# Query-key score matmuls of both attention branches: second pass cut to 64 rows and reordered

A Trainium2 kernel in Tile, reviewed for correctness before it was run.

## The reference

~~~python
import math
import jax, jax.numpy as jnp
from jax import lax
import numpy as np
D_MODEL = 1024
BATCH = 1
SEQ = 1024
DEPTH = 1
DA_HEADS = 4
DA_HEAD_DIM = 64
DA_Q_BLOCK = 128
SW_HEADS = 8
SW_KV_HEADS = 2
SW_HEAD_DIM = 64
SW_WINDOW = 128
D_FF = 2816
CONV_WIDTH = 3
EPS = 1e-6
NEG_INF = -1e30
N_BRANCHES = 2
DA_QK_WIDTH = DA_HEADS * 2 * DA_HEAD_DIM
DA_V_WIDTH = DA_HEADS * 2 * DA_HEAD_DIM
SW_Q_WIDTH = SW_HEADS * SW_HEAD_DIM
SW_KV_WIDTH = SW_KV_HEADS * SW_HEAD_DIM
IN_SPLITS = (DA_QK_WIDTH, DA_QK_WIDTH, DA_V_WIDTH, SW_Q_WIDTH, SW_KV_WIDTH, SW_KV_WIDTH, D_MODEL, D_MODEL)
IN_COLS = 3 * DA_QK_WIDTH + SW_Q_WIDTH + 2 * SW_KV_WIDTH + N_BRANCHES * D_MODEL
kernel_name = "hybrid_diffattn_swa_sinks_convffn"
def rmsnorm(x, w):
    xf = x.astype(jnp.float32)
    y = xf * lax.rsqrt(jnp.mean(xf * xf, axis=-1, keepdims=True) + EPS)
    return (y * w.astype(jnp.float32)).astype(x.dtype)
def alibi_slopes(n_heads):
    h = jnp.arange(1, n_heads + 1, dtype=jnp.float32)
    return jnp.exp2(-8.0 * h / n_heads)
def split_cols(proj):
    idx = []
    acc = 0
    for w in IN_SPLITS[:-1]:
        acc += w
        idx.append(acc)
    return jnp.split(proj, idx, axis=-1)
def diff_attention(q, k, v, lam, lam_init, subln_w):
    B, S, _ = q.shape
    H, d = DA_HEADS, DA_HEAD_DIM
    nb = S // DA_Q_BLOCK
    q = q.reshape(B, S, H, 2, d)
    k = k.reshape(B, S, H, 2, d)
    v = v.reshape(B, S, H, 2 * d)
    slopes = alibi_slopes(H)
    qb = jnp.moveaxis(q.reshape(B, nb, DA_Q_BLOCK, H, 2, d), 1, 0)
    key_pos = jnp.arange(S)
    scale = d ** -0.5
    def block(args):
        q_blk, i = args
        s = jnp.einsum('bqhcd,bshcd->bhcqs', q_blk, k, preferred_element_type=jnp.float32) * scale
        q_pos = i * DA_Q_BLOCK + jnp.arange(DA_Q_BLOCK)
        dist = q_pos[:, None] - key_pos[None, :]
        logits = s - slopes[:, None, None, None] * dist.astype(jnp.float32)
        logits = jnp.where(dist >= 0, logits, NEG_INF)
        p = jax.nn.softmax(logits, axis=-1)
        a = p[:, :, 0] - lam * p[:, :, 1]
        return jnp.einsum('bhqs,bshe->bqhe', a.astype(v.dtype), v)
    o = lax.map(block, (qb, jnp.arange(nb)))
    o = jnp.moveaxis(o, 0, 1).reshape(B, S, H, 2 * d)
    o = rmsnorm(o, subln_w) * (1.0 - lam_init)
    return o.reshape(B, S, H * 2 * d)
def sliding_window_attention(q, k, v, sinks):
    B, S, _ = q.shape
    W, KVH, d = SW_WINDOW, SW_KV_HEADS, SW_HEAD_DIM
    G = SW_HEADS // KVH
    nb = S // W
    qb = q.reshape(B, nb, W, KVH, G, d)
    def windows(t):
        tb = t.reshape(B, nb, W, KVH, d)
        tpad = jnp.concatenate([jnp.zeros_like(tb[:, :1]), tb], axis=1)
        return jnp.concatenate([tpad[:, :-1], tpad[:, 1:]], axis=2)
    kw, vw = windows(k), windows(v)
    s = jnp.einsum('bnqkgd,bnskd->bnkgqs', qb, kw, preferred_element_type=jnp.float32) * (d ** -0.5)
    q_loc = jnp.arange(W) + W
    k_loc = jnp.arange(2 * W)
    dist = q_loc[:, None] - k_loc[None, :]
    key_abs = jnp.arange(nb)[:, None] * W + k_loc[None, :] - W
    valid = ((dist >= 0) & (dist < W))[None, :, :] & (key_abs >= 0)[:, None, :]
    slopes = alibi_slopes(SW_HEADS).reshape(KVH, G)
    logits = s - slopes[:, :, None, None] * dist.astype(jnp.float32)
    logits = jnp.where(valid[None, :, None, None], logits, NEG_INF)
    sink = jnp.broadcast_to(sinks.astype(jnp.float32).reshape(KVH, G, 1, 1), logits.shape[:-1] + (1,))
    p = jax.nn.softmax(jnp.concatenate([logits, sink], axis=-1), axis=-1)[..., :-1]
    o = jnp.einsum('bnkgqs,bnskd->bnqkgd', p.astype(v.dtype), vw)
    return o.reshape(B, S, KVH * G * d)
def conv_ffn(xn, w_up, conv_w, conv_b, w_down):
    S = xn.shape[1]
    u = xn @ w_up
    upad = jnp.pad(u, ((0, 0), (CONV_WIDTH - 1, 0), (0, 0)))
    c = conv_b
    for j in range(CONV_WIDTH):
        c = c + upad[:, j:j + S] * conv_w[j]
    gate, val = jnp.split(c, 2, axis=-1)
    return (jax.nn.silu(gate) * val) @ w_down
def setup_inputs(seed: int = 0) -> dict:
    key = jax.random.key(seed)
    ks = jax.random.split(key, 18)
    f32 = jnp.float32
    nrm = lambda k, shape, s: jax.random.normal(k, shape, f32) * s
    return {
        "x": nrm(ks[0], (BATCH, SEQ, D_MODEL), 1.0),
        "norm_mix_w": 1.0 + nrm(ks[1], (DEPTH, D_MODEL), 0.02),
        "w_in": nrm(ks[2], (DEPTH, D_MODEL, IN_COLS), D_MODEL ** -0.5),
        "lambda_q1": nrm(ks[3], (DEPTH, DA_HEAD_DIM), 0.1),
        "lambda_k1": nrm(ks[4], (DEPTH, DA_HEAD_DIM), 0.1),
        "lambda_q2": nrm(ks[5], (DEPTH, DA_HEAD_DIM), 0.1),
        "lambda_k2": nrm(ks[6], (DEPTH, DA_HEAD_DIM), 0.1),
        "subln_w": 1.0 + nrm(ks[7], (DEPTH, 2 * DA_HEAD_DIM), 0.02),
        "sinks": nrm(ks[8], (DEPTH, SW_HEADS), 0.5),
        "w_br_da": nrm(ks[9], (DEPTH, DA_V_WIDTH, D_MODEL), DA_V_WIDTH ** -0.5),
        "w_br_sw": nrm(ks[10], (DEPTH, SW_Q_WIDTH, D_MODEL), SW_Q_WIDTH ** -0.5),
        "w_mix_out": nrm(ks[11], (DEPTH, D_MODEL, D_MODEL), D_MODEL ** -0.5),
        "norm_ffn_w": 1.0 + nrm(ks[12], (DEPTH, D_MODEL), 0.02),
        "w_up": nrm(ks[13], (DEPTH, D_MODEL, 2 * D_FF), D_MODEL ** -0.5),
        "conv_w": nrm(ks[14], (DEPTH, CONV_WIDTH, 2 * D_FF), CONV_WIDTH ** -0.5),
        "conv_b": nrm(ks[15], (DEPTH, 2 * D_FF), 0.02),
        "w_down": nrm(ks[16], (DEPTH, D_FF, D_MODEL), D_FF ** -0.5),
        "norm_final_w": 1.0 + nrm(ks[17], (D_MODEL,), 0.02),
    }
def reference(x, norm_mix_w, w_in, lambda_q1, lambda_k1, lambda_q2, lambda_k2, subln_w, sinks,
              w_br_da, w_br_sw, w_mix_out, norm_ffn_w, w_up, conv_w, conv_b, w_down, norm_final_w):
    for l in range(DEPTH):
        lam_init = 0.8 - 0.6 * math.exp(-0.3 * l)
        xn = rmsnorm(x, norm_mix_w[l])
        proj = xn @ w_in[l]
        da_q, da_k, da_v, sw_q, sw_k, sw_v, g_da, g_sw = split_cols(proj)
        lam = (jnp.exp(jnp.sum(lambda_q1[l].astype(jnp.float32) * lambda_k1[l].astype(jnp.float32)))
               - jnp.exp(jnp.sum(lambda_q2[l].astype(jnp.float32) * lambda_k2[l].astype(jnp.float32)))
               + lam_init)
        y_da = diff_attention(da_q, da_k, da_v, lam, lam_init, subln_w[l])
        y_sw = sliding_window_attention(sw_q, sw_k, sw_v, sinks[l])
        merged = jax.nn.sigmoid(g_da) * (y_da @ w_br_da[l]) + jax.nn.sigmoid(g_sw) * (y_sw @ w_br_sw[l])
        x = x + merged @ w_mix_out[l]
        xn = rmsnorm(x, norm_ffn_w[l])
        x = x + conv_ffn(xn, w_up[l], conv_w[l], conv_b[l], w_down[l])
    return rmsnorm(x, norm_final_w)
_drawn_inputs = setup_inputs
def setup_inputs(seed=0):
    import zlib
    import numpy as np
    out = dict(_drawn_inputs(seed))
    spreads = {}
    factors = {'norm_mix_w': 3.219,
     'lambda_q1': 4.548,
     'lambda_k1': 3.298,
     'lambda_q2': 64.0,
     'subln_w': 6.116,
     'sinks': 32.133,
     'norm_ffn_w': 4.194,
     'conv_b': 4.136,
     'norm_final_w': 8.241}
    for name, (base, spread) in spreads.items():
        noise = np.random.default_rng([zlib.crc32(name.encode()), seed]).standard_normal(out[name].shape)
        drawn = base * np.exp(spread * noise) if base else spread * noise
        out[name] = __import__('jax').numpy.asarray(drawn.astype(out[name].dtype))
    for name, factor in factors.items():
        out[name] = (out[name] * factor).astype(out[name].dtype)
    return out
~~~

## The kernel before

This version passed the check below.

Parts that the change does not touch are left out, as marked.

~~~python
import math
from contextlib import ExitStack, nullcontext
import numpy as np
import concourse.bass as bass
import concourse.tile as tile
from concourse import mybir
from concourse.masks import make_identity
F32 = mybir.dt.float32
F32R = mybir.dt.float32r
AF = mybir.ActivationFunctionType
ALU = mybir.AluOpType
PSUM = bass.MemoryType.PSUM
DRAM = bass.MemoryType.DRAM
P = 128
D = 1024
T = 1024
KC = D // P
NB = T // P
H2 = 512
DFF = 2816
NF = DFF // P
EPS = 1e-6
RAW = 3
HP, HPB, HR = 19, 9, 9
STORE = (1,9)
DEFER = (4,8)
N1 = 6
N2 = N1 + 8
LPAD, RPAD = 288, 480
HOLD = 1
LAM_INIT = 0.2
HALVES = ((2,), (0, 0, 0, 0, 1, 1, 0, 0), (0, 0, 0, 0, 1, 0, 0, 1), (0, 0, 0, 0, 1, 0, 1, 0), (0, 0, 0, 1, 1, 0, 1, 0), (1, 0, 0, 1, 0, 1, 1, 0), (1, 0, 1, 1, 0, 0, 1, 0), (3,))
NEGMASK = 1e30
C_NM, C_NF, C_NO, C_CB, C_CW, C_SUB, C_QS, C_SINK, C_LAM = 0, 8, 16, 24, 68, 200, 201, 205, 213
NVEC = C_LAM + 256
class Trunk:
# ... lines 37 to 49 left out
    def tl(self, pool, shape, tag, dt=F32, **kw):
        return pool.tile(shape, dt, tag=tag, name=self.name(tag), **kw)
# ... lines 52 to 54 left out
    def ahead(self, n):
        while len(self.wq) < n and self.wsrc and (self.wsrc[0][1] != "pair" or self.uw):
            src, nk, *eng = self.wsrc.pop(0)
            if nk == "sums":
                self.sums = self.split_pair(*self.sum_pair(src, True, "sl"), 1, 3)
            elif nk == "rest":
                self.sums["A22"] = self.load_w(src[1][:, 4:8], 4)
# ... lines 62 to 74 left out
    def sum_pair(self, src, first=False, idle=None):
# ... lines 76 to 83 left out
        if self.behind is not None:
            self.tc.add_manual_dep(i.ins, self.behind.ins.name, mybir.DependencyInfo(mybir.DependencyClass.Sync, mybir.DependencyReason.DATA), reason="operands first")
# ... lines 86 to 150 left out
    def mm3_both(self, ps, w, act, kcs=range(KC), late=(), o=0):
        kcs = list(kcs)
        early = [k for k in kcs if k not in late]
        if early:
            for hf in range(2):
                self.mm3(ps[:, hf * H2:(hf + 1) * H2], w, act, hf, early, True, not late, o)
        if late:
            self.low_last([ps[:, hf * H2:(hf + 1) * H2] for hf in range(2)], w, act, range(2), late, not early, o)
    def low_last(self, pss, w, act, halves, kcs, first, o=0):
        nc = self.nc
        wh, wl = w
        for n, kc in enumerate(kcs):
            for ps, hf in zip(pss, halves):
                ah, _ = act(kc, hf)
                nc.tensor.matmul(ps, wh[:, kc + o, :], ah, start=first and n == 0, stop=False)
                nc.tensor.matmul(ps, wl[:, kc + o, :], ah, start=False, stop=False)
        for n, kc in enumerate(kcs):
            for ps, hf in zip(pss, halves):
                nc.tensor.matmul(ps, wh[:, kc + o, :], act(kc, hf)[1], start=False, stop=n == len(kcs) - 1)
    def mm3(self, ps, w, act, half, kcs=range(KC), first=True, last=True, o=0):
        nc = self.nc
        wh, wl = w
        kcs = list(kcs)
        for n, kc in enumerate(kcs):
            ah, al = act(kc, half)
            nc.tensor.matmul(ps, wh[:, kc + o, :], ah, start=first and n == 0, stop=False)
            nc.tensor.matmul(ps, wh[:, kc + o, :], al, start=False, stop=False)
            nc.tensor.matmul(ps, wl[:, kc + o, :], ah, start=False, stop=last and n == len(kcs) - 1)
    def col_sums(self, ps, sqs, n, c0):
        for b in range(n):
            for k, sq in enumerate(sqs):
                self.nc.tensor.matmul(ps[:, c0 + b:c0 + b + 1], sq[:, b * P:(b + 1) * P], self.ones,
                                      start=k == 0, stop=k == len(sqs) - 1)
    def rstd_cols(self, ssq_ps, n, width):
# ... lines 185 to 193 left out
    def spread(self, ps, rs, b0, n=4):
        for b in range(n):
            self.nc.tensor.transpose(ps[:, b * P:(b + 1) * P], rs[:, b0 + b:b0 + b + 1].to_broadcast([P, P]), self.ident)
    def run(self):
        nc, tc = self.nc, self.tc
        with ExitStack() as ctx:
            for side, n in (("left", LPAD), ("right", RPAD)):
                pad = ctx.enter_context(tc.tile_pool(name=f"pad_{side}", bufs=1, side=side))
                pad.tile([P, n // 4], F32, name=f"pad_{side}_t")
            self.cp = ctx.enter_context(tc.tile_pool(name="cp", bufs=1))
            self.st = ctx.enter_context(tc.tile_pool(name="st", bufs=4))
            self.dp = ctx.enter_context(tc.tile_pool(name="dp", bufs=1, space=DRAM))
            self.ident = self.cp.tile([P, P], F32, name="ident")
            make_identity(nc, self.ident)
            self.ones = self.cp.tile([P, 1], F32, name="ones")
            nc.gpsimd.memset(self.ones, 1.0)
            self.mhalf = self.cp.tile([P, 8], F32, name="mhalf")
            nc.gpsimd.memset(self.mhalf, -0.5)
            self.vecs = self.cp.tile([P, NVEC], F32, name="vecs")
            warm = self.cp.tile([P, 1], F32, name="warm")
            nc.scalar.activation(warm, self.ones, AF.Exp)
            nc.scalar.dma_start(self.vecs, self.vecs_d)
            self.rstd = self.cp.tile([P, T], F32, name="rstd")
            self.gd = self.dp.tile([16, P, T], F32, name="gd")
            self.x2d = self.dp.tile([8, P, T], F32, name="x2d")
            self.hd = self.dp.tile([NF, P, T], F32, name="hd")
            self.sd = self.dp.tile([4, P, KC, P], F32, name="sd")
            self.yd = self.dp.tile([8, P, T], F32, name="yd")
            self.wp = ctx.enter_context(tc.tile_pool(name="wp", bufs=2))
            self.qd = self.dp.tile([18, 2, P, T], F32, name="qd")
            self.xctx = ExitStack()
            self.xp = self.xctx.enter_context(tc.tile_pool(name="xp", bufs=1, side="right", reuse_waits="tile"))
# ... lines 226 to 228 left out
            self.psS = self.pctx.enter_context(tc.tile_pool(name="psS", bufs=2, space=PSUM, reuse_waits="tile"))
            self.psG = self.pctx.enter_context(tc.tile_pool(name="psG", bufs=2, space=PSUM, reuse_waits="tile"))
            self.psT = self.pctx.enter_context(tc.tile_pool(name="psT", bufs=2, space=PSUM, reuse_waits="tile"))
            gctx = ExitStack()
            self.gpool = gctx.enter_context(tc.tile_pool(name="gp", bufs=2, reuse_waits="tile"))
            self.attention()
            self.rest(gctx)
    def plan(self):
# ... lines 237 to 257 left out
        src += [(self.w_dn[m, :, N1:N1 + 8, :], 8) for m in range(4)]
        src += [(pairs[0], "rest")] + [(p, "pair", True, 1) for p in pairs[1:]]
        src += [((self.w_dn[m, :, N2:, :], self.w_dn[m + 4, :, N2:, :]), "second", m) for m in range(4)]
        src += [(self.sd[m], 8) if m < 2 else (self.sd[m], "idle") for m in range(4)]
        self.wsrc, self.wq, self.deep = src, [], False
    def project(self):
        nc, tc = self.nc, self.tc
        self.xh = [self.xp.tile([P, T], F32R, name=f"xh{k}") for k in range(KC)]
        self.xl = [self.xp.tile([P, T], F32R, name=f"xl{k}") for k in range(KC)]
        self.xact = lambda kc, hf: (self.xh[kc][:, hf * H2:(hf + 1) * H2], self.xl[kc][:, hf * H2:(hf + 1) * H2])
        with ExitStack() as ctx:
            e = ctx.enter_context
            psA = self.psT = e(tc.tile_pool(name="psA", bufs=8, space=PSUM, reuse_waits="tile"))
            tx = e(tc.tile_pool(name="tx", bufs=1, side="right", reuse_waits="tile"))
            self.uw = e(tc.tile_pool(name="uwa", bufs=2, reuse_waits="tile"))
            self.sfp = e(tc.tile_pool(name="sfa", bufs=2, reuse_waits="tile")), "sf"
            ts = [[[tx.tile([P, T], F32R, name=f"t{n}{p}{k}") for p in "hl"] for n in ("13", "42")] for k in range(4)]
            acc = self.rstd
            rows = [k + 4 * i for k in range(4) for i in range(2)]
            xr, ws = {}, []
            bank = lambda: self.tl(psA, [P, H2], "t")
            ps = [[bank() for _ in range(2)] for _ in range(3)]
            def blocks(n, kcs):
                wh, wl = ws[n]
                for kc in kcs:
                    for hf in range(2):
                        xh, xl = self.xact(kc, hf)
                        nc.tensor.matmul(ps[n][hf], wh[:, kc, :], xh, start=kc == 0, stop=False)
                        nc.tensor.matmul(ps[n][hf], wh[:, kc, :], xl, start=False, stop=False)
                        nc.tensor.matmul(ps[n][hf], wl[:, kc, :], xh, start=False, stop=kc == rows[-1])
            def diffs(k):
                (a, a2), (b, b2) = ([xr[r][:, hf * H2:(hf + 1) * H2] for hf in range(2)] for r in (k, k + 4))
# ... lines 290 to 297 left out
            with tc.tile_pool(name="xrp", bufs=6, reuse_waits="tile") as xrp:
                def load(kc, cuts=((0, T),)):
                    x = xr[kc] = self.tl(xrp, [P, T], "xr")
                    for a, b in cuts:
                        nc.sync.dma_start(x[:, a:b], self.xT[kc, :, a:b])
                        if not ws:
# ... lines 304 to 308 left out
                def square(kc):
                    x = xr[kc]
                    if kc == rows[0]:
                        nc.scalar.activation(acc, x, AF.Square)
                    else:
# ... lines 314 to 317 left out
                wcol = lambda kc: self.vecs[:, C_NM + kc:C_NM + kc + 1]
                for i, kc in enumerate(rows[:6]):
                    load(kc, ((0, H2), (H2, T)) if i == 0 else ((0, T),))
                    if i in (1, 3):
                        ws.append(self.load_w(*self.wsrc.pop(0), pool=(self.uw, "sh", "sl") if i == 3 else None))
                        blocks(len(ws) - 1, rows[:i + 1])
                for kc in rows[:2]:
                    square(kc)
                diffs(0)
                for kc in rows[6:]:
                    load(kc)
                for kc in rows[2:]:
                    square(kc)
                ssq = bank()
# ... lines 332 to 335 left out
                for hf in range(2):
                    self.mm3(pg[0], wg, self.xact, 0, *((range(5), True, False), (range(5, KC), False, True))[hf])
                    self.spread(ssq, rs, hf * 4)
                    nc.vector.tensor_copy(self.rstd[:, hf * H2:(hf + 1) * H2], ssq)
                parts(0)
                for k in range(1, 4):
                    if k == 3:
                        us = [self.tl(xrp, [P, T], "xr") for _ in range(3)]
                        for hf in range(2):
                            for u, hv in zip(us, ps):
                                cols = slice(hf * H2, (hf + 1) * H2)
                                nc.vector.tensor_tensor(u[:, cols], hv[hf], self.rstd[:, cols], ALU.mult)
                    diffs(k)
# ... lines 349 to 359 left out
            tp = e(tc.tile_pool(name="tpa", bufs=1, reuse_waits="tile"))
            self.w22 = e(tc.tile_pool(name="w22a", bufs=1, reuse_waits="tile"))
# ... lines 362 to 419 left out
    def attention(self):
        nc, tc = self.nc, self.tc
        with ExitStack() as ctx:
            e = ctx.enter_context
            self.ap = e(tc.tile_pool(name="ap", bufs=1, side="right", reuse_waits="tile"))
            self.fpool = e(tc.tile_pool(name="fyp", bufs=1, side="right", reuse_waits="tile"))
            ap = self.ap
            lt = self.tl(self.gpool, [P, 64], "g", bufs=2)
            ls = self.st.tile([P, 4], F32, name="ls")
# ... lines 429 to 433 left out
            self.neglam = self.cp.tile([P, 1], F32, name="neglam")
            nc.vector.tensor_tensor(self.neglam, ls[:, 3:4], ls[:, 2:3], ALU.subtract)
            nc.vector.tensor_scalar(self.neglam, self.neglam, LAM_INIT, None, ALU.subtract)
            self.nsink = self.cp.tile([P, 8], F32, name="nsink")
            nc.vector.tensor_scalar(self.nsink, self.vecs[:, C_SINK:C_SINK + 8], -1.0, None, ALU.mult)
            self.subw = self.cp.tile([P, 1], F32, name="subw")
            nc.vector.tensor_scalar(self.subw, self.vecs[:, C_SUB:C_SUB + 1], 1.0 - LAM_INIT, None, ALU.mult)
            self.bias = ap.tile([P, T + 256], F32, name="bias")
# ... lines 442 to 488 left out
    def q_stacks(self, u):
        r = []
        for m in ((u,), (12, 13), (14, 15))[max(u - 3, 0)]:
            for c in range(2):
                a, b = slice(c * 64, c * 64 + 64), slice(64 - c * 64, 128 - c * 64)
                s = self.tl(self.ap, [P, T], "u", F32R, bufs=11)
                for part, to in enumerate((a, b)):
                    self.nc.sync.dma_start(s[to].bitcast(F32), self.qd[m, part, a])
                r.append(s)
        return r
    def k_stack(self, m, c):
        r = []
        for part in range(2):
            t = self.tl(self.ap, [P, T], "u", F32R, bufs=11)
            for to in range(2):
                self.nc.sync.dma_start(t[64 * to:64 * to + 64].bitcast(F32), self.qd[m, part, c * 64:c * 64 + 64])
            r.append(t)
        return r
    def kv_stacks(self, u):
        return [self.k_stack(4 + u, c) for c in range(2)] if u < 4 else self.k_stack(16, u - 4)
    def v32(self, m):
        v = self.tl(self.fpool, [P, T], "f", bufs=2)
        self.nc.sync.dma_start(v, self.qd[m, 0])
        return v
    def v_parts(self, u):
        nc = self.nc
        v32 = self.v32(8 + u)
        vh = self.tl(self.ap, [P, NB, P], "v", F32R, bufs=3)
        vl = self.tl(self.ap, [P, NB, P], "v", F32R, bufs=3)
        for b0 in (0, 4):
            ps = self.tl(self.psT, [P, 4, P], "t")
            for b in range(4):
                nc.tensor.transpose(ps[:, b, :], v32[:, (b0 + b) * P:(b0 + b + 1) * P], self.ident)
            nc.scalar.copy(vh[:, b0:b0 + 4, :], ps)
            nc.vector.tensor_tensor(vl[:, b0:b0 + 4, :], ps, vh[:, b0:b0 + 4, :].bitcast(F32), ALU.subtract)
        self.vhl = (vh, vl)
    def da_at(self, r):
        t = {}
        for g in range((2 * r + 2 + 3) // 4):
            for part in range(2):
                t[g, part] = self.tl(self.ap, [P, 4, 256], "aT", F32R, bufs=5)
        for part in range(2):
            j = 2 * r + 1
            self.nc.gpsimd.memset(t[j // 4, part][:, j % 4, 0:P].bitcast(F32), 0.0)
        return t
    def da_step(self, h, i, st, aT):
        nc, ap = self.nc, self.ap
        q, k = st
        slope = 4.0 ** -(h + 1)
        w = (i + 1) * P
        lo = P if w == 640 else 0
        cuts = ((0, 256),) if i == 0 else ((0, w),) if w <= H2 else ((0, H2 - lo), (H2 - lo, w))
        pr = []
        for c in range(2):
            sc = self.tl(self.psS, [P, T], "sc")
            qs = q[c][:, i * P:(i + 1) * P]
            for part in range(2):
                for n0, n1 in cuts:
                    nc.tensor.matmul(sc[:, lo + n0:lo + n1], qs, k[c][part][:, n0:n1], start=part == 0, stop=part == 1)
            L = self.tl(ap, [P, T], "L", bufs=4)
            s = self.tl(self.st, [P, 4], "sm", bufs=8)
            o = 896 - i * P
            nc.vector.tensor_tensor_reduce(L[:, :w], sc[:, lo:lo + w], self.bias[:, o:o + w], slope, 3e38, ALU.add, ALU.min, s[:, 0:1])
            nc.scalar.activation(L[:, :w], L[:, :w], AF.Exp, bias=s[:, 0:1], scale=-1.0, accum_out=s[:, 1:2] if c else self.s0[:, i:i + 1])
            pr.append(L)
        nc.vector.reciprocal(s[:, 2:3], s[:, 1:2])
        nc.vector.tensor_scalar(s[:, 3:4], self.s0[:, i:i + 1], s[:, 2:3], self.neglam, ALU.mult, ALU.mult)
        nc.vector.scalar_tensor_tensor(pr[0][:, :w], pr[1][:, :w], s[:, 3:4], pr[0][:, :w], ALU.mult, ALU.add)
        qo = (i % 2) * P
        for j0 in range(0, i + 1, 4):
            nj = min(4, i + 1 - j0)
            ps = self.tl(self.psT, [P, 4, P], "t")
            for j in range(nj):
                nc.tensor.transpose(ps[:, j, :], pr[0][:, (j0 + j) * P:(j0 + j + 1) * P], self.ident)
            hi, lo = aT[j0 // 4, 0], aT[j0 // 4, 1]
            nc.scalar.copy(hi[:, :nj, qo:qo + P], ps[:, :nj, :])
            nc.vector.tensor_tensor(lo[:, :nj, qo:qo + P], ps[:, :nj, :], hi[:, :nj, qo:qo + P].bitcast(F32), ALU.subtract)
    def da_av(self, h, r, aT, y):
        nc = self.nc
        vh, vl = self.vhl
        ps = self.tl(self.psT, [P, H2], "t")
        nj = 2 * r + 2
        for j in range(nj):
            hi, lo = aT[j // 4, 0][:, j % 4, :], aT[j // 4, 1][:, j % 4, :]
            nc.tensor.matmul(ps[:, :256], vh[:, j, :], hi, start=j == 0, stop=False)
            nc.tensor.matmul(ps[:, :256], vh[:, j, :], lo, start=False, stop=False)
            nc.tensor.matmul(ps[:, :256], vl[:, j, :], hi, start=False, stop=j == nj - 1)
        nc.scalar.copy(y[:, r * 256:(r + 1) * 256], ps[:, :256])
    def da_norm(self, h, y):
        nc, ap = self.nc, self.ap
        sqs, s0 = [], self.s0
        for hf in range(2):
            sqs.append(self.tl(ap, [P, H2], "sq", bufs=1))
            nc.scalar.activation(sqs[hf], y[:, hf * H2:(hf + 1) * H2], AF.Square)
            if hf == 0:
# ... lines 584 to 587 left out
            self.col_sums(ssq, sqs[1:], 4, 4)
            r0, t = (self.tl(self.st, [P, NB], n, bufs=2) for n in ("r0", "r2"))
            nc.vector.reciprocal(r0, s0)
            nc.vector.tensor_tensor(t, r0, r0, ALU.mult)
            nc.vector.tensor_tensor(t, t, ssq[:, :NB], ALU.mult)
            rs = self.rstd_cols(t, 8, P)
            nc.gpsimd.tensor_tensor(rs, rs, r0, ALU.mult)
            box.append(rs)
        def half(hf):
            ps = self.tl(self.psT, [P, H2], "t")
            self.spread(ps, box[0], hf * 4)
            yy = y[:, hf * H2:(hf + 1) * H2]
            nc.vector.scalar_tensor_tensor(yy, yy, self.subw, ps, ALU.mult, ALU.mult)
            if hf == 1:
                self.store(self.yd[h], y)
        return [sums, lambda: half(0), lambda: half(1)]
    def sw_v(self, v32):
        nc = self.nc
        self.vsw = [self.tl(self.ap, [P, 4, 2, 2, 64], "v", F32R, bufs=3) for _ in range(2)]
        for n, t in enumerate(self.vsw):
            ps = self.tl(self.psT, [P, 4, 2, 64], "t")
            for b in range(4):
                nc.tensor.transpose(ps[:, b], v32[:, (4 * n + b) * P:(4 * n + b + 1) * P], self.ident)
            nc.scalar.copy(t[:, :, :, 0, :], ps)
            for g in range(2):
                nc.vector.tensor_tensor(t[:, :, g, 1, :], ps[:, :, g, :], t[:, :, g, 0, :].bitcast(F32), ALU.subtract)
    def sw_step(self, g, n, st):
        nc, ap = self.nc, self.ap
        q, k = st
        k0 = max(n - 1, 0) * P
        w = P if n == 0 else 256
        bo = T + (P if n == 0 else 0)
        sc = self.tl(self.psS, [P, 4, 256], "sc")
        s = self.tl(self.st, [P, 4, 4], "sw", bufs=4)
        L = self.tl(ap, [P, 4, 256], "L", bufs=4)
        for h in range(4):
            for part in range(2):
                nc.tensor.matmul(sc[:, h, :], q[h][:, n * P:(n + 1) * P], k[part][:, k0:k0 + 256], start=part == 0, stop=part == 1)
        for h in range(4):
            slope = 2.0 ** -(4 * g + h + 1)
            nc.vector.tensor_tensor_reduce(L[:, h, :w], sc[:, h, :w], self.bias[:, bo:bo + w], slope, 3e38, ALU.add, ALU.min, s[:, 0, h:h + 1])
        sink = self.vecs[:, C_SINK + 4 * g:C_SINK + 4 * g + 4]
        nc.vector.tensor_tensor(s[:, 0, :], s[:, 0, :], self.nsink[:, 4 * g:4 * g + 4], ALU.min)
        nc.vector.tensor_tensor(s[:, 1, :], s[:, 0, :], sink, ALU.add)
        nc.scalar.activation(s[:, 1, :], s[:, 1, :], AF.Exp)
        for h in range(4):
            nc.scalar.activation(L[:, h, :w], L[:, h, :w], AF.Exp, bias=s[:, 0, h:h + 1], scale=-1.0, accum_out=s[:, 2, h:h + 1])
        nc.vector.tensor_tensor(s[:, 2, :], s[:, 2, :], s[:, 1, :], ALU.add)
        self.last = nc.vector.reciprocal(s[:, 3, :], s[:, 2, :])
        for h in range(4):
            eng = nc.gpsimd if h in (3,) else nc.vector
            eng.tensor_scalar(L[:, h, :w], L[:, h, :w], s[:, 3, h:h + 1], None, ALU.mult)
        po = self.tl(self.psT, [P, H2], "t")
        nblk = w // P
        parts = []
        for b in range(nblk):
            ps = self.tl(self.psT, [P, 4, P], "t")
            for h in range(4):
                nc.tensor.transpose(ps[:, h, :], L[:, h, b * P:(b + 1) * P], self.ident)
            pt = self.tl(ap, [P, 2, 4, P], "aT", F32R, bufs=5)
            hi, lo = pt[:, 0], pt[:, 1]
            nc.scalar.copy(hi, ps)
            nc.vector.tensor_tensor(lo, ps, hi.bitcast(F32), ALU.subtract)
            parts.append((hi, lo))
        for b, (hi, lo) in enumerate(parts):
            kb = k0 // P + b
            va = self.vsw[kb // 4][:, kb % 4, g]
            for m, pt in enumerate((hi, lo)):
                nc.tensor.matmul(po, va, pt, start=b == 0 and m == 0, stop=b == nblk - 1 and m == 1)
        t = self.tl(self.gpool, [P, 4, P], "g", bufs=2)[0:64]
        nc.scalar.copy(t, po[64:128].rearrange("p (h q) -> p h q", h=4))
        pv = po[0:64].rearrange("p (c e q) -> p c e q", c=2, e=2)
        tv = t.rearrange("p (c e) q -> p c e q", e=2)
        y = self.tl(ap, [P, 2, P], "ys", bufs=3)
# ... lines 662 to 664 left out
    def rest(self, gctx):
        nc, tc = self.nc, self.tc
        with ExitStack() as ctx:
# ... lines 668 to 670 left out
            with gctx, ExitStack() as bctx:
                yrp = bctx.enter_context(tc.tile_pool(name="yrp", bufs=4, reuse_waits="tile"))
                yp = bctx.enter_context(tc.tile_pool(name="yp", bufs=1, reuse_waits="tile"))
                bp = bctx.enter_context(tc.tile_pool(name="bp", bufs=2, reuse_waits="tile"))
                parts = []
                for c in range(8):
# ... lines 677 to 679 left out
                    parts.append(self.split(*(yp.tile([P, T], F32R, name=f"y{p}{c}") for p in "hl"), r))
# ... lines 681 to 684 left out
                mp = mctx.enter_context(tc.tile_pool(name="mp", bufs=1, side="right", reuse_waits="tile"))
                def first(m):
                    w = self.next_w()
                    gs = []
                    for br in range(2):
# ... lines 690 to 692 left out
                        if m == 0:
                            tc.add_manual_dep(i.ins, self.last.ins.name, mybir.DependencyInfo(mybir.DependencyClass.Sync, mybir.DependencyReason.DATA),
# ... lines 695 to 697 left out
                        gs.append(g)
                    ps = self.tl(self.psS, [P, T], "sc")
                    self.mm3_both(ps, w, yact[0], range(4), late=() if m else range(4))
                    nc.vector.tensor_tensor(gs[0], gs[0], ps, ALU.mult)
                    return w, gs
                def second(m, w, gs):
# ... lines 704 to 708 left out
                    a = mp.tile([P, T], F32R, name=f"mh{m}")
                    b = mp.tile([P, T], F32R, name=f"ml{m}")
                    with tc.high_priority(30) if m == KC - 1 else nullcontext():
                        for c in [slice(hf * H2, (hf + 1) * H2) for hf in range(2)] if m == KC - 1 else [slice(0, T)]:
                            (nc.vector if m >= KC - 2 else nc.gpsimd).tensor_tensor(gs[0][:, c], gs[0][:, c], gs[1][:, c], ALU.add)
                            nc.scalar.copy(a[:, c], gs[0][:, c])
# ... lines 715 to 727 left out
    def mix(self, mh, ml, mctx):
        nc, tc = self.nc, self.tc
        self.fctx = ExitStack()
        self.cpl = self.fctx.enter_context(tc.tile_pool(name="cpl", bufs=2, reuse_waits="tile"))
        self.xctx2 = ExitStack()
        xc = self.xctx2.enter_context(tc.tile_pool(name="xc", bufs=1, reuse_waits="tile"))
        self.B = {}
        xt = {(n, k, p): xc.tile([P, w], F32R, name=f"{n}_{k}{p}") for n, w in (("B11", H2), ("B21", H2), ("T13", T), ("B22", H2)) for k in range(4) for p in "hl"}
        self.sfp = self.xctx2.enter_context(tc.tile_pool(name="sfp", bufs=2, reuse_waits="tile")), "sf"
# ... lines 737 to 740 left out
        xtp = self.tctx.enter_context(tc.tile_pool(name="xtp", bufs=2, reuse_waits="tile"))
        xw = {}
        for i, m in enumerate(self.mix_order):
            x2 = self.tl(xtp, [P, T], "x2")
            nc.sync.dma_start(x2, self.xT[m])
            w = self.next_w()
            ps = self.tl(self.psS, [P, T], "sc")
            self.mm3_both(ps, w, mact, late=(KC - 1,) if i == 0 else ())
            self.flush(0)
# ... lines 750 to 755 left out
            if i == 6:
                pair = self.sum_pair(self.wsrc.pop(0)[0], True)
            if i % 2:
                self.operands(xt, xtp, xw, i // 2)
# ... lines 760 to 767 left out
    def operands(self, xt, xtp, xw, k):
        tt = self.nc.vector.tensor_tensor
        (b11, b12), (b21, b22) = ([xw[kc][:, hf * H2:(hf + 1) * H2] for hf in range(2)] for kc in (k, k + 4))
        def put(name, t):
            hi, lo = self.split(xt[name, k, "h"], xt[name, k, "l"], t)
            if name == "T13":
                self.B["T1", k], self.B["T3", k] = ((hi[:, c], lo[:, c]) for c in (slice(0, H2), slice(H2, T)))
            else:
                self.B[name, k] = hi, lo
# ... lines 777 to 779 left out
        if k == 3:
            self.t42.append(xw[k + 4])
        t4, t2 = (self.t42[k][:, c] for c in (slice(0, H2), slice(H2, T)))
        tt(b11, b12, b11, ALU.subtract)
        tt(b12, b22, b12, ALU.subtract)
        put("T13", xw[k])
        tt(t2, b22, b11, ALU.subtract)
        tt(t4, t2, b21, ALU.subtract)
    def product(self, ps, a, b, ks=range(4), first=True, last=True, skip=False, low_last=False, cols=slice(0, H2)):
        nc = self.nc
        ks = list(ks)
        ah, al = a
        if low_last:
            for n, k in enumerate(ks):
                for i, x in enumerate(self.B[b, k]):
                    nc.tensor.matmul(ps, ah[:, k, :], x[:, cols], start=first and n == i == 0, stop=False, skip_group_check=skip)
            for n, k in enumerate(ks):
                i = nc.tensor.matmul(ps, al[:, k, :], self.B[b, k][0][:, cols], start=False, stop=last and n == len(ks) - 1, skip_group_check=skip)
            return i
        for n, k in enumerate(ks):
            bh, bl = (x[:, cols] for x in self.B[b, k])
            nc.tensor.matmul(ps, ah[:, k, :], bh, start=first and n == 0, stop=False, skip_group_check=skip)
            nc.tensor.matmul(ps, ah[:, k, :], bl, start=False, stop=False, skip_group_check=skip)
            i = nc.tensor.matmul(ps, al[:, k, :], bh, start=False, stop=last and n == len(ks) - 1, skip_group_check=skip)
        return i
    def hidden(self, pair):
        nc, tc = self.nc, self.tc
        with ExitStack() as ctx:
            e = ctx.enter_context
            psF = e(tc.tile_pool(name="psF", bufs=6, space=PSUM, reuse_waits="tile"))
            self.psC = e(tc.tile_pool(name="psC", bufs=2, space=PSUM, reuse_waits="tile"))
            self.psT = psF
            xc2 = e(tc.tile_pool(name="xc2", bufs=1, side="right", reuse_waits="tile"))
            self.uw = e(tc.tile_pool(name="uw", bufs=3, side="right", reuse_waits="tile"))
# ... lines 814 to 818 left out
            for j in range(NF):
                w, ps = ready.pop(j) if j else (w0, {})
                if j == 0:
# ... lines 822 to 824 left out
                    for k in range(4):
                        hi, lo = self.split(*(xc2.tile([P, T], F32R, name=f"T42_{k}{p}") for p in "hl"), self.t42[k])
                        self.B["T4", k], self.B["T2", k] = ((hi[:, c], lo[:, c]) for c in (slice(0, H2), slice(H2, T)))
                        if k == HOLD:
                            self.behind, self.pin = self.lo, True
                    self.tctx.close()
                    tp = e(tc.tile_pool(name="tp", bufs=2, side="right", reuse_waits="tile"))
                    self.w22 = e(tc.tile_pool(name="w22", bufs=1, side="right", reuse_waits="tile"))
# ... lines 833 to 852 left out
                if j == NF - 1:
                    self.defer.pop(0)(lo)
                    w22.tile([P, 104], F32, name="pad_w22")
                    self.xctx2.close()
                    self.uw = self.w22 = None
                    self.open_down()
                    self.deep = True
                    with tc.high_priority(100):
                        self.ahead(2)
# ... lines 862 to 899 left out
    def open_down(self):
        tc = self.tc
        self.dctx = ExitStack()
        self.hrp = self.dctx.enter_context(tc.tile_pool(name="hrp", bufs=HR, reuse_waits="tile"))
        self.hp = self.dctx.enter_context(tc.tile_pool(name="hp", bufs=1, reuse_waits="tile"))
# ... lines 905 to 958 left out
    def conv(self, m, us, tp, after=None):
# ... lines 960 to 962 left out
        if after is not None:
            self.tc.add_manual_dep(i.ins, after.ins.name, mybir.DependencyInfo(mybir.DependencyClass.Sync, mybir.DependencyReason.DATA), reason="later")
# ... lines 965 to 970 left out
    def down(self):
        nc, tc = self.nc, self.tc
        with ExitStack() as ctx:
            e = ctx.enter_context
            psD = self.psD = e(tc.tile_pool(name="psD", bufs=4, space=PSUM, reuse_waits="tile"))
            xp = e(tc.tile_pool(name="x3p", bufs=1, side="right", reuse_waits="tile"))
            self.uw = e(tc.tile_pool(name="uwd", bufs=2, side="right", reuse_waits="tile"))
            self.hpb = e(tc.tile_pool(name="hpb", bufs=1, side="right", reuse_waits="tile"))
# ... lines 979 to 982 left out
            x3 = xp.tile([P, KC, T], F32, name="x3")
            col = lambda m, hf: x3[:, m, hf * H2:(hf + 1) * H2]
            def mms(ps, w, hf, js, a=0, b=H2, each=None):
                for n, j in enumerate(js):
                    h, l = (t[:, a:b] for t in self.hs[hf, j])
                    for i, (v, x) in enumerate(((w[0], h), (w[0], l), (w[1], h))):
                        nc.tensor.matmul(ps, v[:, n, :], x, start=n == i == 0, stop=n == len(js) - 1 and i == 2)
                    if each:
                        each(n)
# ... lines 992 to 999 left out
            for i, (m, c) in enumerate(self.pieces):
# ... lines 1001 to 1005 left out
                for hf in range(2):
# ... lines 1007 to 1009 left out
                    for q, j in enumerate(js):
                        h, l = self.hs[hf, j]
                        for p, (v, x) in enumerate(((w[0], h), (w[0], l), (w[1], h))):
                            nc.tensor.matmul(pss[m, hf], v[:, q, :], x, start=c == q == p == 0, stop=c == 1 and q == n - 1 and p == 2 and (m > 3 or hf > 0))
                if i in (2, 8):
                    ms = slice(4 - i // 8 * 4, 8 - i // 8 * 4)
                    nc.sync.dma_start(x3[:, ms], self.x2d[ms].rearrange("m p t -> p m t"))
                for _ in range(n if i < 2 else 1):
# ... lines 1018 to 1032 left out
            for m in range(4):
                wh, wl = self.next_w()
                y, ps = bank(1), pss[m, 0]
                ys.append(y)
                self.product(y, (wh[:, 0:4], wl[:, 0:4]), "B11", skip=True, low_last=True)
                self.product(ps, (wh[:, 4:8], wl[:, 4:8]), "B21", first=False)
                for p in (y, ps):
# ... lines 1040 to 1074 left out
            for m, y in enumerate(ys):
# ... lines 1076 to 1078 left out
                for x in (col(m, 1), col(m + 4, 1)):
                    tt(x, x, ps, ALU.add)
                self.product(y, w["S2"], "T2", first=False, skip=True)
                i = tt(col(m, 1), col(m, 1), y, ALU.add)
                if m == 0:
# ... lines 1084 to 1090 left out
                if m < 3:
                    diffs(m + 1, i)
                self.product(y, w["S3"], "T3", first=False, skip=True)
                for hf in range(2):
                    tt(col(m + 4, hf), col(m + 4, hf), y, ALU.add)
# ... lines 1096 to 1112 left out
            def seventh(m):
                self.product(ys[m], ws[m]["S3"], "2T3", first=False, skip=True)
                evac(ys[m], m + 4, 0)
                tt(col(m + 4, 1), col(m + 4, 1), ys[m], ALU.add)
            for m in range(4):
# ... lines 1118 to 1120 left out
                ys.append(y)
                self.product(y, w["A11"], "2B11", skip=True, low_last=True)
                tt(col(m, 0), col(m, 0), y, ALU.add)
                self.product(ps, w["A12"], "2B21")
# ... lines 1125 to 1129 left out
                tt(col(m + 4, 0), col(m + 4, 0), ps, ALU.subtract)
                self.product(y, w["S2"], "2T2", first=False, skip=True)
                tt(col(m, 1), col(m, 1), y, ALU.add)
                with ExitStack() as queue:
# ... lines 1134 to 1139 left out
            def fifth(m, w, a=0, b=H2):
                ps = bank(0)[:, :b - a]
                self.product(ps, [x[:, 0:4] for x in w], "2T1", skip=True, cols=slice(a, b))
                evac(ps, m + 4, 1, a, b)
                return ps
            def third(m, w, ps, a=0, b=H2, last=False):
                self.product(ps, [x[:, 4:8] for x in w], "2B22", first=False, skip=True, cols=slice(a, b))
                return evac(ps, m, 1, a, b, last)
            def step(n=1):
# ... lines 1149 to 1159 left out
            for a, b in ((0, q), (q, H2)):
                p = []
                for m in (2, 3):
                    p.append(fifth(m, ws[m], a, b))
                    step()
                ends = [third(2, ws[2], p[0], a, b, True)]
                if not a:
                    step()
                ends.append(third(3, ws[3], p[1], a, b, True))
                with tc.issue_after(self.square.ins):
                    for _, weigh in ends:
# ... lines 1171 to 1179 left out
    def last_norm(self, psD, sqs, x3, t0, a, b, pieces):
        nc = self.nc
        n, box = (b - a) // P, []
        def sums():
# ... lines 1184 to 1189 left out
            for k, sq in enumerate(sqs):
                for i, x in enumerate(ssq):
                    nc.tensor.matmul(x, sq[:, i * P:(i + 1) * P], self.ones, start=k == 0, stop=k == len(sqs) - 1)
            box.append(self.rstd_cols(ssq, n, D))
        def spread():
# ... lines 1195 to 1226 left out
def kernel(x, norm_mix_w, w_in, lambda_q1, lambda_k1, lambda_q2, lambda_k2, subln_w, sinks,
# ... lines 1228 to 1231 left out
    rep = lambda v: np.broadcast_to(a(v).reshape(1, -1), (P, a(v).size))
    qs = np.empty((P, 4), np.float32)
    for h in range(8):
        qs[64 * (h % 2):64 * (h % 2) + 64, h // 2] = -0.125 * 2.0 ** (h + 1)
# ... lines 1236 to 1251 left out
    for name, v in ins.items():
        arrays[f"in_{name}"] = v
        args.append(nc.dram_tensor(f"in_{name}", v.shape, mybir.dt.from_np(v.dtype), kind="ExternalInput").ap())
    out = nc.dram_tensor("out_T", (KC, P, T), F32, kind="ExternalOutput").ap()
# ... lines 1256 to 1261 left out
~~~

## The change

Each query stack holds the high part of a head in one 64-row half and the low part in the other. The second pass against the low key part therefore also computed a negligible low-by-low product. The change contracts that pass over the 64 high rows only and orders the two row halves so that most neighbouring matmuls occupy different row groups of the array and can overlap. The order and the start flags are chosen so that neighbours in different row groups write different PSUM banks and accumulation stays correct.

~~~diff
--- before.py
+++ after.py
@@ -538,14 +538,17 @@
         w = (i + 1) * P
         lo = P if w == 640 else 0
         cuts = ((0, 256),) if i == 0 else ((0, w),) if w <= H2 else ((0, H2 - lo), (H2 - lo, w))
         pr = []
-        for c in range(2):
-            sc = self.tl(self.psS, [P, T], "sc")
-            qs = q[c][:, i * P:(i + 1) * P]
-            for part in range(2):
-                for n0, n1 in cuts:
-                    nc.tensor.matmul(sc[:, lo + n0:lo + n1], qs, k[c][part][:, n0:n1], start=part == 0, stop=part == 1)
+        scs = [self.tl(self.psS, [P, T], "sc") for _ in range(2)]
+        for c, sc in enumerate(scs):
+            for n0, n1 in cuts:
+                nc.tensor.matmul(sc[:, lo + n0:lo + n1], q[c][:, i * P:(i + 1) * P], k[c][0][:, n0:n1], start=True, stop=False)
+        for n0, n1 in cuts:
+            for c, sc in enumerate(scs):
+                rows = slice(64 * c, 64 * c + 64)
+                nc.tensor.matmul(sc[:, lo + n0:lo + n1], q[c][rows, i * P:(i + 1) * P], k[c][1][rows, n0:n1], start=False, stop=True)
+        for c, sc in enumerate(scs):
             L = self.tl(ap, [P, T], "L", bufs=4)
             s = self.tl(self.st, [P, 4], "sm", bufs=8)
             o = 896 - i * P
             nc.vector.tensor_tensor_reduce(L[:, :w], sc[:, lo:lo + w], self.bias[:, o:o + w], slope, 3e38, ALU.add, ALU.min, s[:, 0:1])
@@ -620,10 +623,12 @@
         sc = self.tl(self.psS, [P, 4, 256], "sc")
         s = self.tl(self.st, [P, 4, 4], "sw", bufs=4)
         L = self.tl(ap, [P, 4, 256], "L", bufs=4)
         for h in range(4):
-            for part in range(2):
-                nc.tensor.matmul(sc[:, h, :], q[h][:, n * P:(n + 1) * P], k[part][:, k0:k0 + 256], start=part == 0, stop=part == 1)
+            nc.tensor.matmul(sc[:, h, :], q[h][:, n * P:(n + 1) * P], k[0][:, k0:k0 + 256], start=h % 2 == 0, stop=False, skip_group_check=True)
+        for h in (0, 3, 1, 2):
+            rows = slice(64 * (h % 2), 64 * (h % 2) + 64)
+            nc.tensor.matmul(sc[:, h, :], q[h][rows, n * P:(n + 1) * P], k[1][rows, k0:k0 + 256], start=False, stop=True, skip_group_check=True)
         for h in range(4):
             slope = 2.0 ** -(4 * g + h + 1)
             nc.vector.tensor_tensor_reduce(L[:, h, :w], sc[:, h, :w], self.bias[:, bo:bo + w], slope, 3e38, ALU.add, ALU.min, s[:, 0, h:h + 1])
         sink = self.vecs[:, C_SINK + 4 * g:C_SINK + 4 * g + 4]
~~~

## The check

The check is the build for the chip, then a run in the instruction-level simulator with its race detector on. The run must end, and the outputs must be finite and agree with the reference within bounds. The ways it can end:

A. it passes
B. a data race: two accesses to the same memory (SBUF, PSUM or DRAM) that nothing orders, a PSUM bank conflict among them
C. a semaphore race: a wait that different increments can meet, or an increment or clear that is not ordered with a wait and can change what the wait sees
D. deadlock or hang: instructions wait on each other for ever, whether the build finds the cycle, the simulator stops, or the run times out
E. NaN or inf turns up in an output or on the way
F. wrong values: finite, but they differ from the reference by more than the check allows
G. a read of memory that was never written or still holds another tile's data, or an access out of bounds
H. the build refuses the kernel: no space, an operand or instruction that the hardware rules do not allow, or a check of the builder such as low-precision accumulation
I. the chip stops the program with an error

## The review, before the run

**Row selection.** `q_stacks` fills `s[to]` from `self.qd[m, part, a]` with `to` in `(a, b)`, so part 0 lies on rows `64*c..64*c+64` and part 1 on the other half. `k_stack` copies each part to both halves. The full pass with `k[c][0]` gives q0·k0 + q1·k0. The new pass with `rows = slice(64 * c, 64 * c + 64)` gives q0·k1. Only q1·k1 is lost. In the window branch the stacks come as two values of `m` times two of `c`, so `h % 2` is `c` and the rows match again. Both operands start at the same partition, 0 or 64, which is a legal row-tile position. The output starts at partition 0.

**Numerics.** Dropping low times low is what `mm3` and `product` already do. This needs part 0 to be the high part. The code storing `qd` is not shown, but `v32` takes part 0 alone as the whole value, and `split` is used in "hl" order throughout.

**Accumulation bits, differential branch.** Each `sc` is `[P, T]` fp32, two banks. The cuts are one range of 256 to 512 columns, or two ranges meeting at column 512. For w = 640, `lo` = 128 gives 128..512 and 512..768. Every group thus has its own bank: up to four groups are open, in four banks, and no start clears another group. The old code also held two groups open at once without skipping the check.

**Accumulation bits, window branch.** `sc` is `[P, 4, 256]`, 1 KiB per head, so heads 0 and 1 share a bank and heads 2 and 3 share the next. `start=h % 2 == 0` sets the flag on heads 0 and 2 only. The PSUM page of the Trainium skill says a start clears the bits of the whole 2 KiB bank over the written quadrants. Head 1 therefore finds clear bits and overwrites, as does head 3. The second pass finds set bits and adds. A start on every head would have lost the partial sums of heads 0 and 2. `skip_group_check=True` is set on every score matmul of this branch. Tile's bank tracking keeps head 0 before head 1 and head 2 before head 3, so a start cannot slip behind its neighbour.

**Row-tile collisions.** The same skill page warns that different row tiles must not write one bank together. In `da_step` the low rows write only `scs[0]` and the high rows only `scs[1]`, so they never share a bank. In `sw_step` the order `(0, 3, 1, 2)` gives low/bank 0, high/bank 1, high/bank 0, low/bank 1. Neighbours in different row groups use different banks. Head 1 follows head 3 in the same row group, by which time head 0 has finished. This is the place that deserves the least trust: it depends on issue order and on the bank-clearing rule.

**Slots.** `psS` has two buffers, and `scs` now takes both before any reader runs. The next step's first write to each waits only for the `tensor_tensor_reduce` reading the previous occupant. That reader needs an `L` slot (4) and an `sm` slot (8), neither of which waits on `psS`. Overlap shrinks, but no cycle forms.

**Readers.** The vector reads follow all writes in program order, and Tile orders them by bank. After the loop `s` is still the c = 1 tile, and `pr` keeps its order. `lo` is rebound only after the scores are read.

**Bounds and initial data.** `k0 + 256` reaches at most 1024. Both row halves of `q` and `k` are loaded by DMA before use. For i = 0 and n = 0 the extra 128 columns are written but not read, as before.

**Build rules.** A 64-row float32r matmul is new in the visible code. Moving widths remain at least 256, and no shown rule forbids it.

Chances: A 86%, B 3%, C 0.5%, D 1.5%, E 1%, F 3%, G 1%, H 3.5%, I 0.5%.

Forecast: A.

## The result

The version failed with a data race.

~~~text
PsumBankConflict: PSUM bank conflict (core 0): PE WRITE(sc_712_3765) and the earlier PE WRITE(sc_712_3765) both use PSUM bank 1, partitions 0-31, and nothing orders them: the earlier instruction is PE instruction #1941 and engine PE is only synchronized with PE instructions through #1933. PSUM collision: two Tensor Engine matmuls from different row tiles (stationary operands at SBUF partitions 64 and 0, tiling mode 64x128) write the same PSUM bank quadrant (partitions 0-127 and 0-127) without ordering. The PE array runs different row tiles of one tiling mode concurrently; on trn2 this is NRT error 1004 (PSUM_COLLISION) at 4 or more fp32 columns per matmul and silently wrong sums at 1-2 columns. Order the two with a semaphore wait, or put them on different banks. (neuron-cc's scheduler fences such pairs, in a pass concourse does not run; Tile serializes the accesses to each PSUM bank.)
Prior Instruction I-3773 :  PE Matmult wait:S[DMAHW1_49]>=336 out=[dt.float32@sc_712_3765_set+768:[[1024, 128], [1, 256]]] in=[dt.float32r@u_706_3742_set+65536:[[1024, 64], [1, 256]], dt.float32r@u_704_3736_set+65536:[[1024, 64], [1, 128]]] start_tensor_calc=False stop_tensor_calc=True tile_size=(64, 128) tile_position=(64, 0) 
Current Instruction I-3775 :  PE Matmult out=[dt.float32@sc_712_3765_set+512:[[1024, 128], [1, 256]]] in=[dt.float32r@u_706_3742_set:[[1024, 64], [1, 256]], dt.float32r@u_703_3733_set:[[1024, 64], [1, 128]]] start_tensor_calc=False stop_tensor_calc=True tile_size=(64, 128) tile_position=(0, 0)  update:S[PE_49]+=3
~~~

## The repair

A later version passed the same check. Against the failing version:

~~~diff
--- before.py
+++ after.py
@@ -617,26 +617,27 @@
     def sw_step(self, g, n, st):
         nc, ap = self.nc, self.ap
         q, k = st
         k0 = max(n - 1, 0) * P
         w = P if n == 0 else 256
         bo = T + (P if n == 0 else 0)
         sc = self.tl(self.psS, [P, 4, 256], "sc")
         s = self.tl(self.st, [P, 4, 4], "sw", bufs=4)
         L = self.tl(ap, [P, 4, 256], "L", bufs=4)
+        at = lambda h: sc[:, 2 * (h % 2) + h // 2]
+        for h in (0, 2, 1, 3):
+            nc.tensor.matmul(at(h), q[h][:, n * P:(n + 1) * P], k[0][:, k0:k0 + 256], start=h < 2, stop=False, skip_group_check=True)
         for h in range(4):
-            nc.tensor.matmul(sc[:, h, :], q[h][:, n * P:(n + 1) * P], k[0][:, k0:k0 + 256], start=h % 2 == 0, stop=False, skip_group_check=True)
-        for h in (0, 3, 1, 2):
             rows = slice(64 * (h % 2), 64 * (h % 2) + 64)
-            nc.tensor.matmul(sc[:, h, :], q[h][rows, n * P:(n + 1) * P], k[1][rows, k0:k0 + 256], start=False, stop=True, skip_group_check=True)
+            nc.tensor.matmul(at(h), q[h][rows, n * P:(n + 1) * P], k[1][rows, k0:k0 + 256], start=False, stop=h > 1, skip_group_check=True)
         for h in range(4):
             slope = 2.0 ** -(4 * g + h + 1)
-            nc.vector.tensor_tensor_reduce(L[:, h, :w], sc[:, h, :w], self.bias[:, bo:bo + w], slope, 3e38, ALU.add, ALU.min, s[:, 0, h:h + 1])
+            nc.vector.tensor_tensor_reduce(L[:, h, :w], at(h)[:, :w], self.bias[:, bo:bo + w], slope, 3e38, ALU.add, ALU.min, s[:, 0, h:h + 1])
         sink = self.vecs[:, C_SINK + 4 * g:C_SINK + 4 * g + 4]
         nc.vector.tensor_tensor(s[:, 0, :], s[:, 0, :], self.nsink[:, 4 * g:4 * g + 4], ALU.min)
         nc.vector.tensor_tensor(s[:, 1, :], s[:, 0, :], sink, ALU.add)
         nc.scalar.activation(s[:, 1, :], s[:, 1, :], AF.Exp)
         for h in range(4):
             nc.scalar.activation(L[:, h, :w], L[:, h, :w], AF.Exp, bias=s[:, 0, h:h + 1], scale=-1.0, accum_out=s[:, 2, h:h + 1])
         nc.vector.tensor_tensor(s[:, 2, :], s[:, 2, :], s[:, 1, :], ALU.add)
         self.last = nc.vector.reciprocal(s[:, 3, :], s[:, 2, :])
         for h in range(4):
~~~

## Why

**The fault.** It lies in the second pass of `sw_step`. The loop `for h in (0, 3, 1, 2):` slices `rows` at 64 * (h % 2). Heads 0 and 2 therefore run on the row tile at partition 0, and heads 1 and 3 on the row tile at partition 64. The output stays `sc[:, h, :]` in a `[P, 4, 256]` fp32 tile, at 1 KiB per head and two heads per 2 KiB bank.

| order | head | row tile | columns | bank of `sc` |
|---|---|---|---|---|
| 1 | 0 | 0 | 0–255 | 0 |
| 2 | 3 | 64 | 768–1023 | 1 |
| 3 | 1 | 64 | 256–511 | 0 |
| 4 | 2 | 0 | 512–767 | 1 |

Each bank is written by both row tiles.

**The message.** The prior instruction writes `+768`, which is 3 × 256, at `tile_position=(64, 0)`. That is head 3. The current one writes `+512`, which is 2 × 256, at `tile_position=(0, 0)`. That is head 2. The stationary operand of head 3 is read at `+65536`, which is row 64 of 1024 elements with column offset 0. So `n * P` is 0 and this is the trip n = 0.

By the code only head 1 stands between the two. It uses row tile 64 and bank 0, and orders nothing for head 2. The printed head 2 instruction carries no wait. The engine is synchronized with itself only through #1933, and head 3 is #1941.

The old code had no such pair, because every score matmul contracted all 128 rows. The change introduced the row tiles.

**What the repair does.** The line `at = lambda h: sc[:, 2 * (h % 2) + h // 2]` maps heads 0, 1, 2, 3 to slots 0, 2, 1, 3. Heads 0 and 2 (row tile 0) now share bank 0, and heads 1 and 3 (row tile 64) share bank 1. In the second pass no bank of `sc` receives both row tiles, so the condition itself is gone. This is a cure, not a way to quiet the check.

Three changes follow from the new layout:

- `start=h < 2` is needed. Heads 0 and 1 are now the first writers of their banks. With the old `start=h % 2 == 0`, head 2 would clear head 0's bits in bank 0, and bank 1 would have no start at all.
- The `tensor_tensor_reduce` must read `at(h)[:, :w]`, or heads 1 and 2 would take each other's scores.
- `stop=h > 1` marks the last write in each bank. The PSUM page of the Trainium skill gives `last_mm` no observable effect on hardware.

The first-pass order `(0, 2, 1, 3)` is not needed for correctness. Order 0, 1, 2, 3 with the same flags would also start each bank first (not run). The second-pass order 0, 1, 2, 3 now alternates row tiles and banks together. With `at(h)` any order keeps the row tiles on separate banks.

`da_step` is unchanged by the repair and the repaired version passed. There, low rows write only `scs[0]` and high rows only `scs[1]`, in separate banks.

**Not settled.** Heads 0 and 1 form the same kind of pair in bank 0 and come earlier, yet the report names heads 3 and 2. Head 3 carries a wait on a DMA semaphore, which may have kept the first pair apart in the simulator, but nothing shown confirms it.

## On a chip

The PSUM page of the Trainium skill says that writes from two row tiles of one tiling mode into one bank and quadrant are not arbitrated and raise error 1004 at four or more fp32 columns per matmul, and these matmuls write 256. Whether heads 3 and 2 really overlap on silicon with head 1 between them is not shown, so harm on a chip is a real hazard but not a measured one here.

## The review in hindsight

The review had the facts about row tiles and banks in hand. It stated that different row tiles must not write one bank together, and it listed "low/bank 0, high/bank 1, high/bank 0, low/bank 1". That list already shows both banks written by both row tiles.

The step that went wrong is: "Neighbours in different row groups use different banks. Head 1 follows head 3 in the same row group, by which time head 0 has finished." It tested adjacent instructions, and for heads 0 and 1 it replaced ordering with a guess about timing. It did not discuss heads 3 and 2, two positions apart, which is the pair reported.

The review's sentence "Tile's bank tracking keeps head 0 before head 1" concerned the start flags of the first pass, which contracts all 128 rows, and it is not the error. The message says that Tile serializes the accesses to each PSUM bank, yet the printed head 2 instruction carries no semaphore wait that orders it after head 3.

Grouping the four writes by bank instead of by sequence would have shown it before any run: bank 0 gets heads 0 and 1, rows 0 and 64; bank 1 gets heads 2 and 3, rows 0 and 64. The review did name this as the place deserving the least trust, yet gave B only 3%. Its reading of row selection, `psS` slots and `da_step` is consistent with the repaired run. The window branch's start flags as reviewed were replaced by the repair, so that run does not test them.

## What to carry to other kernels

When a change cuts a matmul's contraction to part of the rows, list for every PSUM bank all the row tiles that write it, not just neighbouring instructions. Two row tiles of one tiling mode on one bank and quadrant need a cure such as a semaphore wait, an explicit drain or separate banks; their issue order on the tensor engine does not count as order between them. Laying outputs out so that no bank is written by two row tiles removed this conflict here, but the start flags and every reader must move with the layout.
